# A change to a kernel

A Trainium2 kernel in Tile. Each change is traced through the code before it is run; then its result is given, and at the end why.

## The inputs

From the reference program:

~~~python
D_MODEL = 1024
BATCH = 1
SEQ = 2048
DEPTH = 2
N_MEM = 256
HEAD_DIM = 64
EPS = 1e-6
A_HEADS = 8
A_WIDTH = A_HEADS * HEAD_DIM
CHUNK = 128
POOL_WINDOWS = (2, 4, 8, 16)
B_GROUPS = len(POOL_WINDOWS)
B_GROUP_DIM = 128
B_WIDTH = B_GROUPS * B_GROUP_DIM
C_Q_HEADS = 8
C_KV_HEADS = 2
C_GROUP = C_Q_HEADS // C_KV_HEADS
C_Q_WIDTH = C_Q_HEADS * HEAD_DIM
C_KV_WIDTH = C_KV_HEADS * HEAD_DIM
WINDOW = 128
BLOCK = 128
D_WIDTH = 512
CONV_WIDTH = 31
M_HEADS = 4
M_WIDTH = M_HEADS * HEAD_DIM
OUT_WIDTH = A_WIDTH + B_WIDTH + M_WIDTH
EVEN_SIZES = (A_WIDTH, A_WIDTH, A_WIDTH, B_WIDTH, B_WIDTH, M_WIDTH, M_WIDTH)
ODD_SIZES = (C_Q_WIDTH, C_KV_WIDTH, C_KV_WIDTH, C_Q_WIDTH, D_WIDTH, D_WIDTH, D_WIDTH, M_WIDTH, M_WIDTH)
EVEN_IN = sum(EVEN_SIZES)
ODD_IN = sum(ODD_SIZES)
N_EVEN = (DEPTH + 1) // 2
N_ODD = DEPTH // 2
kernel_name = "hybrid_gmlp_pool_swa_conv_memory_trunk"
_first_inputs = setup_inputs
_narrow_inputs = setup_inputs
~~~

The reference program's inputs, by name, type and shape:

~~~text
x: float32 [1, 2048, 1024]
mem: float32 [1, 256, 1024]
norm_g: float32 [2, 1024]
mem_norm_g: float32 [1024]
w_mem_kv: float32 [2, 1024, 512]
m_qnorm: float32 [2, 64]
m_knorm: float32 [2, 64]
w_in_even: float32 [1, 1024, 3072]
w_out_even: float32 [1, 1280, 1024]
a_ln_g: float32 [1, 512]
a_ln_b: float32 [1, 512]
a_ws: float32 [1, 8, 128, 128]
a_bs: float32 [1, 8, 128]
b_w: float32 [1, 4, 128, 128]
b_scale: float32 [1, 512]
w_in_odd: float32 [1, 1024, 3328]
w_out_odd: float32 [1, 1280, 1024]
c_qnorm: float32 [1, 64]
c_knorm: float32 [1, 64]
c_sink: float32 [1, 8]
d_dw: float32 [1, 31, 512]
d_dw_b: float32 [1, 512]
d_ln_g: float32 [1, 512]
d_ln_b: float32 [1, 512]
d_pw: float32 [1, 512, 512]
~~~

## The kernel

This version passes the check below.

~~~python
from contextlib import ExitStack
import numpy as np
import concourse.bass as bass
import concourse.tile as tile
from concourse import mybir
from concourse.masks import make_identity
from concourse._compat import with_exitstack
F32 = mybir.dt.float32
F32R = mybir.dt.float32r
AF = mybir.ActivationFunctionType
ALU = mybir.AluOpType
AX = mybir.AxisListType
PSUM = bass.MemoryType.PSUM
P = 128
S = 2048
D = 1024
TB = 512
NB = S // TB
NT = TB // P
KC = D // P
EPS = 1e-6
NEG = -1e30
TAPS = 31
HALO = TAPS - 1
WINDOWS = (2, 4, 8, 16)
_KEPT = (("ng0", 8), ("ng1", 8), ("alng", 4), ("dwb", 4), ("dlg", 4), ("dlb", 4), ("sink", 8),
         ("mask", 256), ("invc", 64), ("bones", 2))
_ONCE = (("mg", 8), ("alnb", 4), ("bsc", 4), ("dw", 4 * TAPS), ("mq0", 64), ("mk0", 64), ("mq1", 64), ("mk1", 64),
         ("cq", 64), ("ck", 64))
_COLS = {}
def _layout(which, parts):
    off = 0
    for name, n in parts:
        _COLS[name] = (which, off, off + n)
        off += n
    return off
_NKEPT = _layout(0, _KEPT)
_NONCE = _layout(1, _ONCE)
@with_exitstack
def trunk(ctx: ExitStack, tc: tile.TileContext, x, mem, par, par1, wkv, w_v, w_cm0, w_kvc, w_cm1, w_o0, w_o1, awt, bw, dpw, abse, out):
    nc = tc.nc
    V, A, G, T = nc.vector, nc.scalar, nc.gpsimd, nc.tensor
    const = ctx.enter_context(tc.tile_pool(name="const", bufs=1))
    wp = ctx.enter_context(tc.tile_pool(name="wp", bufs=3))
    big = ctx.enter_context(tc.tile_pool(name="big", bufs=1))
    sb = ctx.enter_context(tc.tile_pool(name="sb", bufs=1))
    sm = ctx.enter_context(tc.tile_pool(name="sm", bufs=2))
    ps = ctx.enter_context(tc.tile_pool(name="ps", bufs=1, space=PSUM))
    def bank(tag, bufs):
        return ps.tile([P, TB], F32, tag=tag, name=tag, bufs=bufs)
    def mm_bank():
        return bank("mm", 2)
    def tr_bank():
        return bank("tr", 2)
    def sc_bank():
        return bank("sc", 2)
    def pv_bank():
        return bank("pv", 1)
    def short(dt=F32):
        return sb.tile([P, 528], dt, tag="u2", name="u2", bufs=4)
    def half(tag, bufs, dt=F32):
        return sb.tile([P, TB], dt, tag=tag, name=tag, bufs=bufs)
    def small(tag, n):
        return sm.tile([P, n], F32, tag=f"s{n}", name=tag, bufs={1: 6, 2: 6, 4: 8, 6: 2, 8: 10, 16: 4, 32: 2}[n])
    pc = const.tile([P, _NKEPT], F32, name="pc")
    nc.sync.dma_start(pc, par)
    once = sb.tile([P, D], F32, tag="row", name="once", bufs=4)
    nc.sync.dma_start(once[:, :_NONCE], par1)
    def par_of(name):
        t, a, b = _COLS[name]
        return (pc, once)[t][:, a:b]
    ident = const.tile([P, P], F32, name="ident")
    make_identity(nc, ident)
    nhalf = const.tile([P, 32], F32, name="nhalf")
    V.memset(nhalf, -0.5)
    ones = const.tile([P, 64], F32, name="ones")
    V.memset(ones, 1.0)
    xtail = const.tile([P, 4, HALO], F32, name="xtail")
    V.memset(xtail, 0.0)
    def hi_of(hi, raw):
        A.copy(hi, raw)
    def lo_of(eng, lo, raw, hi):
        eng.tensor_tensor(lo, raw, hi.bitcast(F32), op=ALU.subtract)
    def mm3(out, lh, ll, rh, rl, first, last):
        T.matmul(out, lhsT=lh, rhs=rh, start=first, stop=False)
        T.matmul(out, lhsT=lh, rhs=rl, start=False, stop=False)
        T.matmul(out, lhsT=ll, rhs=rh, start=False, stop=last)
    turns = [0]
    def wslot(src, n=1024):
        raw = wp.tile([P, 1024], F32, tag="wr", name="wr", bufs=2)[:, :n]
        hi = wp.tile([P, 1024], F32R, tag="wh", name="wh", bufs=3)[:, :n]
        lo = wp.tile([P, 1024], F32R, tag="wl", name="wl", bufs=3)[:, :n]
        nc.sync.dma_start(raw, src)
        hi_of(hi, raw)
        turns[0] += 1
        lo_of(V if turns[0] % 3 == 0 else G, lo, raw, hi)
        return hi, lo
    def view(pair, pat, **kw):
        return [t.rearrange(pat, **kw) for t in pair]
    def rsq(tag, src, n, mul):
        t = small(tag + "a", n)
        if mul is None:
            V.tensor_scalar(t, src, EPS, None, op0=ALU.add)
        else:
            V.tensor_scalar(t, src, mul, EPS, op0=ALU.mult, op1=ALU.add)
        r = small(tag + "b", n)
        G.tensor_tensor(r, t, nhalf[:, :n], op=ALU.pow)
        return r
    def normed(src, dst, gains):
        junk = sb.tile([P, D], F32, tag="pt", name="junk", bufs=2)
        ssq = small("nss", 1)
        A.activation(junk, src, AF.Square, accum_out=ssq)
        r = rsq("nrs", ssq, 1, 1.0 / D)
        A.activation(src, src, AF.Copy, scale=r)
        for j in range(2):
            tb = tr_bank()
            for i in range(4):
                c = (4 * j + i) * P
                T.transpose(tb[:, i * P:(i + 1) * P], src[:, c:c + P], ident)
            hi, lo = dst(j, 0), dst(j, 1)
            t = half("xt", 1)
            t3 = t.rearrange("p (k t) -> p k t", k=4)
            V.tensor_tensor(t3, tb.rearrange("p (k t) -> p k t", k=4),
                            gains[:, 4 * j:4 * j + 4].unsqueeze(2).to_broadcast([P, 4, P]), op=ALU.mult)
            hi_of(hi, t3)
            lo_of(V, lo, t3, hi)
    def xn_tile():
        return [big.tile([P, KC, TB], F32R, tag=t, name=t, bufs=1) for t in ("xnh", "xnl")]
    def row_tile():
        return sb.tile([P, D], F32, tag="p", name="x", bufs=4)
    wt = const.tile([P, 8, P], F32, name="wt")
    abias = const.tile([P, 4, P], F32, name="abias")
    bsc = const.tile([P, 4], F32, name="bsc")
    dwh = const.tile([P, 4, TAPS], F32, name="dwh")
    nsink = const.tile([P, 8], F32, name="nsink")
    gk = [const.tile([P, 64], F32, name=f"gk{i}") for i in range(3)]
    htail = const.tile([P, 4, HALO], F32, name="htail")
    ktail = const.tile([P, 3, P], F32R, name="ktail")
    vtail = const.tile([P, P], F32, name="vtail")
    mkv = [tc.dram_tile([2, P, TB], F32, name=f"mkv{l}") for l in range(2)]
    def prep_even():
        nc.sync.dma_start(wt, awt)
        nc.sync.dma_start(abias, abse)
        for h in range(8):
            G.affine_select(out=wt[:, h, :], in_=wt[:, h, :], pattern=[[1, P]], base=0,
                            channel_multiplier=-1, compare_op=ALU.is_ge, fill=0.0)
        pb = tr_bank()
        for h in range(8):
            T.matmul(pb[64 * (h % 2):64 * (h % 2) + 64, (h // 2) * P:(h // 2 + 1) * P],
                     lhsT=ones, rhs=wt[:, h, :], start=True, stop=True)
        for i in range(4):
            V.scalar_tensor_tensor(
                abias[:, i, :], pb[:, i * P:(i + 1) * P], par_of("alnb")[:, i:i + 1],
                abias[:, i, :], op0=ALU.mult, op1=ALU.add)
        V.tensor_scalar(bsc, par_of("bsc"), 0.5, None, op0=ALU.mult)
    def prep_odd():
        V.tensor_scalar(dwh.rearrange("p a b -> p (a b)"), par_of("dw"), 0.5, None, op0=ALU.mult)
        V.tensor_scalar(nsink, par_of("sink"), -1.0, None, op0=ALU.mult)
        V.tensor_tensor(gk[2], par_of("cq"), par_of("ck"), op=ALU.mult)
        V.memset(htail, 0.0)
        V.tensor_copy(ktail, htail.rearrange("p a b -> p (a b)")[:, :1].unsqueeze(2).to_broadcast([P, 3, P]))
        V.memset(vtail, 0.0)
    def prep_mem():
        memt = [[sb.tile([P, 4, 256], F32R, tag="p", name="p", bufs=4) for _ in range(2)] for _ in range(2)]
        hx = sb.tile([P, 4, HALO + TB], F32, tag="hx", name="hx", bufs=1).rearrange("p a b -> p (a b)")
        for mt in range(2):
            r = hx[:, mt * D:(mt + 1) * D]
            nc.sync.dma_start(r, mem[mt * P:(mt + 1) * P, :])
            normed(r, lambda j, i: memt[i][j][:, :, mt * P:(mt + 1) * P], par_of("mg"))
        for l in range(2):
            V.tensor_tensor(gk[l], par_of(f"mq{l}"), par_of(f"mk{l}"), op=ALU.mult)
            kv = sb.tile([P, 2, 2, 256], F32, tag="pt", name="kv", bufs=2)
            for hf in range(2):
                ws = [view(wslot(wkv[l, hf, q]), "p (k n) -> p k n", k=4) for q in range(2)]
                for mt in range(2):
                    pb = mm_bank()[:, :256]
                    ms = slice(mt * P, (mt + 1) * P)
                    for k in range(KC):
                        wh, wl = ws[k // 4]
                        mm3(pb, memt[0][k // 4][:, k % 4, ms], memt[1][k // 4][:, k % 4, ms],
                            wh[:, k % 4, :], wl[:, k % 4, :], k == 0, k == KC - 1)
                    if hf:
                        A.copy(kv[:, 1, mt, :], pb)
                    else:
                        mem_keys(l, mt, pb, kv[:, 0])
            nc.sync.dma_start(mkv[l].rearrange("a p m -> p a m"), kv.rearrange("p a b m -> p a (b m)"))
    def mem_keys(l, mt, pb, dst):
        sq = short()
        A.activation(sq[:, :256], pb, AF.Square)
        ss = small("mss", 4)
        V.tensor_reduce(ss, sq[:, :256].rearrange("p (h d) -> p h d", h=4), axis=AX.X, op=ALU.add)
        r = rsq("mrs", ss, 4, 1.0 / 64)
        kn = short()
        kv3 = kn[:, :256].rearrange("p (h d) -> p h d", h=4)
        V.tensor_tensor(kv3, pb.rearrange("p (h d) -> p h d", h=4),
                        r.unsqueeze(2).to_broadcast([P, 4, 64]), op=ALU.mult)
        V.tensor_tensor(kv3, kv3, gk[l].unsqueeze(1).to_broadcast([P, 4, 64]), op=ALU.mult)
        tb = tr_bank()
        for c in range(2):
            T.transpose(tb[:, c * P:(c + 1) * P], kn[:, c * P:(c + 1) * P], ident)
        A.copy(dst.rearrange("p c (t m) -> p c t m", t=2)[:, :, mt, :], tb[:, :256].rearrange("p (c m) -> p c m", c=2))
    lowr, high = slice(0, 64), slice(64, 128)
    def stack_keys(dst, src):
        for g, rows in enumerate((lowr, high)):
            for to in (lowr, high):
                A.copy(dst[to, g], src[rows])
            lo_of(V, dst[rows, 2], src[rows], dst[rows, g])
    def stack_queries(pb):
        qq = [half("q", 8, F32R) for _ in range(2)]
        for g, (rows, other) in enumerate(((lowr, high), (high, lowr))):
            A.copy(qq[g][rows], pb[rows])
            lo_of(V, qq[g][other], pb[rows], qq[g][rows])
        return qq
    def score(out, q, g, cols, keys):
        rows = (lowr, high)[g]
        T.matmul(out, lhsT=q[g][:, cols], rhs=keys[:, g], start=True, stop=False)
        T.matmul(out, lhsT=q[g][rows, cols], rhs=keys[rows, 2], start=False, stop=True)
    bg = []
    def pump(n):
        for _ in range(n):
            if bg:
                bg.pop(0)()
    def proj(xn, w_cm, unit, n_bg=2):
        wh, wl = view(wslot(w_cm[unit]), "p (k c) -> p k c", k=KC)
        pb = mm_bank()
        for k in range(KC):
            mm3(pb, wh[:, k, :], wl[:, k, :], xn[0][:, k, :], xn[1][:, k, :], k == 0, k == KC - 1)
        pump(n_bg)
        return pb
    def finish(y):
        hi = half("yh", 4, F32R)
        lo = half("yl", 4, F32R)
        hi_of(hi, y)
        lo_of(V, lo, y, hi)
        return hi, lo
    def gate(st, w_cm, unit):
        pb = proj(st["xn"], w_cm, unit)
        th = short()
        A.activation(th[:, :TB], pb, AF.Tanh, scale=0.5)
        y = half("gt", 6)
        V.scalar_tensor_tensor(y, th[:, :TB], 1.0, pb, op0=ALU.add, op1=ALU.mult)
        return y
    def queries(st, w_cm, units, heads, tag):
        qs = []
        sp = pv_bank()
        s4 = sp[:, :NT * heads].rearrange("p (t h) -> p t h", t=NT)
        for n, u in enumerate(units):
            pb = proj(st["xn"], w_cm, u)
            q = stack_queries(pb)
            sq = short()
            A.activation(sq[:, :TB], pb, AF.Square)
            for tt in range(NT):
                if heads == 8:
                    o = s4[:, tt, n:n + 5:4]
                else:
                    o = s4[:, tt, 2 * n:2 * n + 2]
                T.matmul(o, lhsT=sq[:, tt * P:(tt + 1) * P], rhs=par_of("bones"), start=True, stop=True)
            qs.append(q)
        t = small(tag + "a", NT * heads)
        V.tensor_scalar(t, sp[:, :NT * heads], 64 * EPS, None, op0=ALU.add)
        r = small(tag + "b", NT * heads)
        G.tensor_tensor(r, t, nhalf[:, :NT * heads], op=ALU.pow)
        return qs, r.rearrange("p (t h) -> p t h", t=NT)
    def p_tile():
        return sb.tile([P, 4, 256], F32, tag="p", name="p", bufs=4)
    def weigh(p, rd):
        for h in range(4):
            G.tensor_scalar(p[:, h, :], p[:, h, :], rd[:, h:h + 1], 1.0, op0=ALU.mult, op1=ALU.mult)
    def turn(p):
        pt = sb.tile([P, 2, 4, P], F32, tag="pt", name="pt", bufs=2)
        for m in range(2):
            tb = tr_bank()
            for h in range(4):
                T.transpose(tb[:, h * P:(h + 1) * P], p[:, h, m * P:(m + 1) * P], ident)
            dst = pt[:, m].rearrange("p h t -> p (h t)")
            if m == 0:
                A.copy(dst, tb)
            else:
                V.tensor_copy(dst, tb)
        return pt
    def mem_scores(km, qs, qr, tt):
        p = p_tile()
        mx = small("mmx", 4)
        banks = [sc_bank() for _ in range(2)]
        for n in range(2):
            for hh in range(2):
                score(banks[hh][:, n * 256:(n + 1) * 256], qs[n], hh, slice(tt * P, (tt + 1) * P), km[:, :, n, :])
        for hh in range(2):
            V.tensor_reduce(mx[:, hh:hh + 3:2], banks[hh].rearrange("p (n m) -> p n m", n=2), axis=AX.X, op=ALU.max)
        nb = small("mnb", 4)
        V.scalar_tensor_tensor(nb, mx, -1.0, qr[:, tt, :], op0=ALU.mult, op1=ALU.mult)
        den = small("mde", 4)
        for h in range(4):
            A.activation(p[:, h, :], banks[h % 2][:, (h // 2) * 256:(h // 2) * 256 + 256], AF.Exp,
                         bias=nb[:, h:h + 1], scale=qr[:, tt, h:h + 1], accum_out=den[:, h:h + 1])
        rd = small("mrd", 4)
        V.reciprocal(rd, den)
        weigh(p, rd)
        return p
    def mem_values(ys, vm, p, tt):
        pt = turn(p)
        pv = pv_bank()
        for h in range(4):
            for mt in range(2):
                T.matmul(pv[64 * (h % 2):64 * (h % 2) + 64, (h // 2) * P:(h // 2 + 1) * P],
                         lhsT=vm[:, mt, h * 64:(h + 1) * 64], rhs=pt[:, mt, h, :],
                         start=(mt == 0), stop=(mt == 1), skip_group_check=True)
        for n in range(2):
            yv = ys[n][:, tt * P:(tt + 1) * P]
            V.scalar_tensor_tensor(yv, pv[:, n * P:(n + 1) * P], 0.5, yv, op0=ALU.mult, op1=ALU.mult)
    def load_mem(l):
        km = sb.tile([P, 3, 2, 256], F32R, tag="km", name="km", bufs=1)
        vm = sb.tile([P, 2, 256], F32, tag="vm", name="vm", bufs=1)
        t = short()[:, :TB]
        nc.sync.dma_start(t, mkv[l][0])
        nc.sync.dma_start(vm.rearrange("p a b -> p (a b)"), mkv[l][1])
        stack_keys(km, t.rearrange("p (c m) -> p c m", c=2))
        return km, vm
    def memory(l, q, ys, fill):
        qs, qr = q
        km, vm = load_mem(l)
        ps_ = [None] * NT
        for tt in range(NT + 1):
            if tt < NT:
                ps_[tt] = mem_scores(km, qs, qr, tt)
            if tt > 0:
                mem_values(ys, vm, ps_[tt - 1], tt - 1)
            if tt < NT:
                fill(tt)
        return [finish(y) for y in ys]
    def load_xn(src, gains):
        xn = xn_tile()
        for tt in range(NT):
            r = row_tile()
            nc.sync.dma_start(r, src[tt * P:(tt + 1) * P, :])
            normed(r, lambda j, i: xn[i][:, 4 * j:4 * j + 4, tt * P:(tt + 1) * P], gains)
        return xn
    def out_steps(st, first, ys):
        rows = st["rows"]
        w_o = w_o1 if st["odd"] else w_o0
        n = len(ys)
        steps = []
        def step(hf, tt, ws):
            if not ws:
                ws.extend(view(wslot(w_o[hf, first // 2 + q]), "p (k n) -> p k n", k=2) for q in range(n // 2))
            cs = slice(hf * TB, (hf + 1) * TB)
            rs = slice(tt * P, (tt + 1) * P)
            pb = mm_bank()
            for j in range(n):
                wh, wl = ws[j // 2]
                mm3(pb, ys[j][0][:, rs], ys[j][1][:, rs], wh[:, j % 2, :], wl[:, j % 2, :], j == 0, j == n - 1)
            pump(2)
            V.tensor_tensor(rows[tt][:, cs], pb, rows[tt][:, cs], op=ALU.add)
        for hf in range(2):
            ws = []
            steps += [lambda hf=hf, tt=tt, ws=ws: step(hf, tt, ws) for tt in range(NT)]
        return steps
    def project_out(st, first, ys):
        for f in out_steps(st, first, ys):
            f()
    def start_rows(st, src):
        st["rows"] = [sb.tile([P, D], F32, tag="row", name="row", bufs=4) for _ in range(NT)]
        for tt in range(NT):
            nc.sync.dma_start(st["rows"][tt], src[tt * P:(tt + 1) * P, :])
    def store_rows(st, dst):
        for tt in range(NT):
            nc.sync.dma_start(dst[tt * P:(tt + 1) * P, :], st["rows"][tt])
    def pool_windows(st, df_, g):
        hx, b, w = st["hx"], st["b"], WINDOWS[g]
        pb = proj(st["xn"], w_cm0, 8 + g)
        A.copy(hx[:, g, HALO:], pb)
        n = TB + w - 2
        cur = short()
        lo = HALO + TB - n
        G.tensor_tensor(cur[:, :n], hx[:, g, lo:lo + n], hx[:, g, lo - 1:lo - 1 + n], op=ALU.add)
        step = 2
        while step < w:
            m = n - step
            nxt = short()
            G.tensor_tensor(nxt[:, :m], cur[:, step:step + m], cur[:, :m], op=ALU.add)
            cur, n, step = nxt, m, 2 * step
        V.tensor_copy(xtail[:, g, :], hx[:, g, TB:])
        df = hx[:, g, HALO:]
        n = 16 if b == 0 else 0
        if n:
            t16 = small("t16", n)
            V.tensor_tensor(t16, cur[:, :n], par_of("invc")[:, g * n:(g + 1) * n], op=ALU.mult)
            V.tensor_tensor(df[:, :n], t16, df[:, :n], op=ALU.subtract)
        V.scalar_tensor_tensor(df[:, n:], cur[:, n:TB], 1.0 / w, df[:, n:], op0=ALU.mult, op1=ALU.subtract)
        df_[g] = df
    def pool_map(st, g, df, wb):
        y = gate(st, w_cm0, 12 + g)
        hi = short(F32R)[:, :TB]
        lo = short(F32R)[:, :TB]
        hi_of(hi, df)
        lo_of(V, lo, df, hi)
        pv = pv_bank()
        mm3(pv, wb[0][:, g, :], wb[1][:, g, :], hi, lo, True, True)
        V.scalar_tensor_tensor(y, pv, bsc[:, g:g + 1], y, op0=ALU.mult, op1=ALU.mult)
        return finish(y)
    def sgu(st, i, xhs):
        y = gate(st, w_cm0, 4 + i)
        pv = pv_bank()
        for hh in range(2):
            for tt in range(NT):
                T.matmul(pv[64 * hh:64 * hh + 64, tt * P:(tt + 1) * P],
                         lhsT=xhs[tt][:, (2 * i + hh) * 64:(2 * i + hh + 1) * 64],
                         rhs=wt[:, 2 * i + hh, :], start=True, stop=True)
        t1 = short()[:, :TB]
        V.scalar_tensor_tensor(
            t1.rearrange("p (c t) -> p c t", c=NT), pv.rearrange("p (c t) -> p c t", c=NT),
            par_of("alng")[:, i:i + 1], abias[:, i, :].unsqueeze(1).to_broadcast([P, NT, P]),
            op0=ALU.mult, op1=ALU.add)
        pb = proj(st["xn"], w_cm0, i)
        V.scalar_tensor_tensor(t1, pb, 0.5, t1, op0=ALU.mult, op1=ALU.mult)
        V.tensor_tensor(y, t1, y, op=ALU.mult)
        return finish(y)
    def even(st, prepare):
        b, xn = st["b"], st["xn"]
        start_rows(st, x[b * TB:(b + 1) * TB, :])
        xhs = [half("xc", 4) for _ in range(NT)]
        for hf in range(2):
            ws = [view(wslot(w_v[hf, j]), "p (k n) -> p k n", k=4) for j in range(2)]
            for tt in range(NT):
                pb = mm_bank()[:, :256]
                ts = slice(tt * P, (tt + 1) * P)
                for k in range(KC):
                    wh, wl = ws[k // 4]
                    mm3(pb, xn[0][:, k, ts], xn[1][:, k, ts], wh[:, k % 4, :], wl[:, k % 4, :], k == 0, k == KC - 1)
                A.copy(xhs[tt][:, hf * 256:(hf + 1) * 256], pb)
                if hf:
                    standard(xhs[tt], xhs[tt])
        q = queries(st, w_cm0, (16, 17), 4, "qm")
        gm = [gate(st, w_cm0, 18 + n) for n in range(2)]
        if b == 0:
            prep_mem()
        hx = st["hx"] = sb.tile([P, 4, HALO + TB], F32, tag="hx", name="hx", bufs=1)
        V.tensor_copy(hx[:, :, :HALO], xtail)
        df = [None] * 4
        ym = memory(0, q, gm, lambda tt: pool_windows(st, df, tt))
        wb = view(wslot(bw, TB), "p (g d) -> p g d", g=4)
        yb = [pool_map(st, g, df[g], wb) for g in range(2)]
        project_out(st, 8, ym)
        yb += [pool_map(st, g, df[g], wb) for g in range(2, 4)]
        ya = [sgu(st, 0, xhs)]
        project_out(st, 4, yb)
        for i in range(1, 4):
            ya.append(sgu(st, i, xhs))
        prepare()
        project_out(st, 0, ya)
        store_rows(st, h1[b])
    def standard(pb, xh):
        bs = small("bst", 6)
        V.bn_stats(bs, pb)
        ag = small("bag", 2)
        V.bn_aggr(ag, bs)
        r = rsq("ars", ag[:, 1:2], 1, None)
        V.tensor_scalar(xh, pb, ag[:, 0:1], r, op0=ALU.subtract, op1=ALU.mult)
        return xh
    def glu(st, u):
        hx = st["hx"]
        pb = proj(st["xn"], w_cm1, 12 + u)
        th = short()
        A.activation(th[:, :TB], pb, AF.Tanh, scale=0.5)
        pa = proj(st["xn"], w_cm1, 8 + u)
        V.scalar_tensor_tensor(hx[:, u, HALO:], th[:, :TB], 1.0, pa, op0=ALU.add, op1=ALU.mult)
        V.tensor_copy(htail[:, u, :], hx[:, u, TB:])
        cv = half("xc", 4)
        st["conv"].append(cv)
        acc = bank("cv", 1)
        def tap(k):
            dst = cv if k == TAPS - 1 else acc
            src = hx[:, u, k:k + TB]
            w = dwh[:, u, k:k + 1]
            if k == 0:
                V.tensor_scalar(dst, src, w, par_of("dwb")[:, u:u + 1], op0=ALU.mult, op1=ALU.add)
            else:
                V.scalar_tensor_tensor(dst, src, w, acc, op0=ALU.mult, op1=ALU.add)
        bg.extend(lambda k=k: tap(k) for k in range(TAPS))
    def keys(st):
        xn, kt, va = st["xn"], st["kt"], st["va"]
        ws = [view(wslot(w_kvc[q]), "p (k n) -> p k n", k=4) for q in range(2)]
        for tt in range(NT):
            pb = mm_bank()
            ts = slice(tt * P, (tt + 1) * P)
            for k in range(KC):
                wh, wl = ws[k // 4]
                mm3(pb[:, :256], xn[0][:, k, ts], xn[1][:, k, ts], wh[:, k % 4, :], wl[:, k % 4, :],
                    k == 0, k == KC - 1)
            pump(2)
            ss = small("kss", 2)
            sq = short()
            for h in range(2):
                A.activation(sq[:, h * 64:h * 64 + 64], pb[:, h * 64:h * 64 + 64], AF.Square, accum_out=ss[:, h:h + 1])
            A.copy(va[:, 1 + tt, :], pb[:, P:2 * P])
            r = rsq("krs", ss, 2, 1.0 / 64)
            kn = sb.tile([P, P], F32, tag="kn", name="kn", bufs=1)
            for h in range(2):
                V.scalar_tensor_tensor(kn[:, h * 64:h * 64 + 64], pb[:, h * 64:h * 64 + 64], r[:, h:h + 1], gk[2],
                                       op0=ALU.mult, op1=ALU.mult)
            tb = tr_bank()
            T.transpose(tb[:, :P], kn, ident)
            stack_keys(kt[:, :, P + tt * P:P + (tt + 1) * P], tb[:, :P])
        V.tensor_copy(ktail, kt[:, :, TB:].bitcast(F32))
        V.tensor_copy(vtail, va[:, NT, :])
    def odd(st, prepare):
        b, xn = st["b"], st["xn"]
        start_rows(st, h1[b])
        hx = sb.tile([P, 4, HALO + TB], F32, tag="hx", name="hx", bufs=1)
        V.tensor_copy(hx[:, :, :HALO], htail)
        kt = sb.tile([P, 3, P + TB], F32R, tag="kt", name="kt", bufs=1)
        va = sb.tile([P, NT + 1, P], F32, tag="va", name="va", bufs=1)
        V.tensor_copy(kt[:, :, :P], ktail.bitcast(F32))
        V.tensor_copy(va[:, 0, :], vtail)
        st.update(hx=hx, kt=kt, va=va, conv=[])
        keys(st)
        glu(st, 0)
        q = queries(st, w_cm1, (0, 1, 2, 3), 8, "qc")
        gc = [gate(st, w_cm1, 4 + n) for n in range(4)]
        pps = [None] * NT
        for tt in range(NT + 1):
            if tt < NT:
                pps[tt] = swa_scores(st, q, tt)
            if tt > 0:
                swa_values(st, gc, pps[tt - 1], tt - 1)
            if tt < 3:
                glu(st, 1 + tt)
            elif tt == 3:
                qm = queries(st, w_cm1, (20, 21), 4, "qm")
        yc = [finish(y) for y in gc]
        gm = [gate(st, w_cm1, 22 + n) for n in range(2)]
        steps = out_steps(st, 0, yc)
        def fill(tt):
            for f in steps[2 * tt:2 * tt + 2]:
                f()
        ym = memory(1, qm, gm, fill)
        gd = [gate(st, w_cm1, 16 + u) for u in range(4)]
        hd = conv_norm(st)
        prepare()
        project_out(st, 8, ym)
        project_out(st, 4, conv_mix(st, hd, gd))
        store_rows(st, out[b * TB:(b + 1) * TB, :])
    def swa_scores(st, q, tt):
        qs, qr = q
        kt = st["kt"]
        k0 = P if st["b"] == 0 and tt == 0 else 0
        mask = par_of("mask")[:, k0:]
        pp = [p_tile(), p_tile()]
        if k0:
            for p in pp:
                G.memset(p[:, :, :k0], NEG)
        mx = small("cmx", 8)
        for n2 in range(2):
            banks = [sc_bank() for _ in range(2)]
            for i in range(2):
                n = 2 * n2 + i
                for g in range(2):
                    score(banks[g][:, i * 256 + k0:(i + 1) * 256], qs[n], g, slice(tt * P, (tt + 1) * P),
                          kt[:, :, tt * P + k0:tt * P + 256])
            for g in range(2):
                for i in range(2):
                    n = 2 * n2 + i
                    V.tensor_tensor_reduce(pp[g][:, n, k0:], banks[g][:, i * 256 + k0:(i + 1) * 256], mask, scale=1.0,
                                           scalar=-3e38, op0=ALU.add, op1=ALU.max,
                                           accum_out=mx[:, 4 * g + n:4 * g + n + 1])
        nb = small("cnb", 8)
        V.scalar_tensor_tensor(nb, mx, -1.0, qr[:, tt, :], op0=ALU.mult, op1=ALU.mult)
        V.tensor_tensor(nb, nb, nsink, op=ALU.min)
        es = small("ces", 8)
        V.tensor_tensor(es, par_of("sink"), nb, op=ALU.add)
        A.activation(es, es, AF.Exp)
        den = small("cde", 8)
        for g in range(2):
            for n in range(4):
                h = 4 * g + n
                A.activation(pp[g][:, n, :], pp[g][:, n, :], AF.Exp,
                             bias=nb[:, h:h + 1], scale=qr[:, tt, h:h + 1], accum_out=den[:, h:h + 1])
        V.tensor_tensor(den, den, es, op=ALU.add)
        rd = small("crd", 8)
        V.reciprocal(rd, den)
        for g in range(2):
            weigh(pp[g], rd[:, 4 * g:4 * g + 4])
        return pp
    def swa_values(st, ys, pp, tt):
        pts = [turn(pp[g]) for g in range(2)]
        pv = pv_bank()
        for m in range(2):
            for g in range(2):
                T.matmul(pv[64 * g:64 * g + 64, :], lhsT=st["va"][:, tt + m, 64 * g:64 * g + 64],
                         rhs=pts[g][:, m].rearrange("p h t -> p (h t)"), start=(m == 0), stop=(m == 1),
                         skip_group_check=True)
        for n in range(4):
            yv = ys[n][:, tt * P:(tt + 1) * P]
            V.scalar_tensor_tensor(yv, pv[:, n * P:(n + 1) * P], 0.5, yv, op0=ALU.mult, op1=ALU.mult)
    def conv_norm(st):
        pump(len(bg))
        cv = st["conv"]
        xhs = []
        for tt in range(NT):
            if tt % 2 == 0:
                pair = p_tile().rearrange("p h m -> p (h m)")
            tb = tr_bank()
            for u in range(4):
                T.transpose(tb[:, u * P:(u + 1) * P], cv[u][:, tt * P:(tt + 1) * P], ident)
            xhs.append(standard(tb, pair[:, (tt % 2) * TB:(tt % 2 + 1) * TB]))
        hd = []
        for u in range(4):
            tb = tr_bank()
            for tt in range(NT):
                T.transpose(tb[:, tt * P:(tt + 1) * P], xhs[tt][:, u * P:(u + 1) * P], ident)
            yy = short()
            A.activation(yy[:, :TB], tb, AF.Identity, scale=par_of("dlg")[:, u:u + 1], bias=par_of("dlb")[:, u:u + 1])
            th = short()
            A.activation(th[:, :TB], yy[:, :TB], AF.Tanh, scale=0.5)
            h = cv[u]
            V.scalar_tensor_tensor(h, th[:, :TB], 1.0, yy[:, :TB], op0=ALU.add, op1=ALU.mult)
            if u % 2 == 0:
                pair = [sb.tile([P, 4, 256], F32R, tag="p", name="p", bufs=4).rearrange("p h m -> p (h m)")
                        for _ in range(2)] if u == 0 else pair
            hi = half("q", 8, F32R)
            lo = pair[u // 2][:, (u % 2) * TB:(u % 2 + 1) * TB]
            hi_of(hi, h)
            lo_of(V, lo, h, hi)
            hd.append((hi, lo))
        return hd
    def conv_mix(st, hd, ys):
        ws = [view(wslot(dpw[q]), "p (k n) -> p k n", k=2) for q in range(2)]
        for u in range(4):
            pb = mm_bank()
            for k in range(4):
                us = slice(u * P, (u + 1) * P)
                wh, wl = ws[k // 2]
                mm3(pb, wh[:, k % 2, us], wl[:, k % 2, us], hd[k][0], hd[k][1], k == 0, k == 3)
            V.scalar_tensor_tensor(ys[u], pb, 0.25, ys[u], op0=ALU.mult, op1=ALU.mult)
        return [finish(y) for y in ys]
    h1 = [tc.dram_tile([TB, D], F32, name=f"h1_{b}") for b in range(NB)]
    order = [(0, 0), (0, 1), (1, 0), (0, 2), (1, 1), (0, 3), (1, 2), (1, 3)][:_STAGES]
    prep_even()
    prep_odd()
    xns = {0: load_xn(x[0:TB, :], par_of("ng0"))}
    for n, (is_odd, b) in enumerate(order):
        def prepare():
            if n + 1 < len(order):
                o2, b2 = order[n + 1]
                src = h1[b2] if o2 else x[b2 * TB:(b2 + 1) * TB, :]
                xns[n + 1] = load_xn(src, par_of("ng1" if o2 else "ng0"))
        st = dict(odd=is_odd, b=b, xn=xns.pop(n))
        (odd if is_odd else even)(st, prepare)
_STAGES = 8
_TC = dict(schedule_with_timeline_sim=True)
_INS = ["x", "mem", "par", "par1", "wkv", "w_v", "w_cm0", "w_kvc", "w_cm1", "w_o0", "w_o1", "awt", "bw", "dpw", "abse"]
def _cm_units(w, cols):
    u = w.reshape(KC, P, w.shape[1])[:, :, cols]
    u = u.reshape(KC, P, len(cols) // P, P)
    return np.ascontiguousarray(u.transpose(2, 1, 0, 3)).reshape(len(cols) // P, P, KC * P)
def _tm_slots(w, per):
    k, n = w.shape
    v = w.reshape(k // P // per, per, P, n).transpose(0, 2, 1, 3)
    return np.ascontiguousarray(v).reshape(k // P // per, P, per * n)
def _chan(v):
    return v.reshape(-1, P).T
def _rep(v):
    return np.broadcast_to(v.reshape(1, -1), (P, v.size))
def _lay_out(i):
    a = {}
    f = np.float32
    a["x"] = i["x"][0]
    a["mem"] = i["mem"][0]
    w0, w1 = i["w_in_even"][0], i["w_in_odd"][0]
    a["w_cm0"] = _cm_units(w0, np.r_[0:512, 1024:3072])
    a["w_v"] = np.stack([_tm_slots(w0[:, 512 + 256 * h:768 + 256 * h], 4) for h in range(2)])
    hp = np.concatenate([np.arange(64) + 64 * h for h in (0, 4, 1, 5, 2, 6, 3, 7)])
    a["w_cm1"] = _cm_units(w1, np.r_[hp, 768 + hp, 1280:3328])
    a["w_kvc"] = _tm_slots(w1[:, 512:768], 4)
    a["wkv"] = np.stack([[_tm_slots(w[:, 256 * h:256 * h + 256], 4) for h in range(2)] for w in i["w_mem_kv"]])
    rows1 = np.r_[hp, 512:1280]
    for n, w in (("w_o0", i["w_out_even"][0]), ("w_o1", i["w_out_odd"][0][rows1])):
        a[n] = np.stack([_tm_slots(w[:, h * TB:(h + 1) * TB], 2) for h in range(2)])
    a["awt"] = i["a_ws"][0].transpose(2, 0, 1)
    a["bw"] = i["b_w"][0].transpose(1, 0, 2).reshape(P, 4 * P)
    a["dpw"] = _tm_slots(i["d_pw"][0], 2)
    par = np.zeros((P, _NKEPT), f)
    par1 = np.zeros((P, _NONCE), f)
    def put(name, v):
        t, s, e = _COLS[name]
        (par, par1)[t][:, s:e] = v
    put("ng0", _chan(i["norm_g"][0]))
    put("ng1", _chan(i["norm_g"][1]))
    put("mg", _chan(i["mem_norm_g"]))
    for n, s in (("alng", "a_ln_g"), ("alnb", "a_ln_b"), ("bsc", "b_scale"), ("dwb", "d_dw_b"),
                 ("dlg", "d_ln_g"), ("dlb", "d_ln_b")):
        put(n, _chan(i[s][0]))
    put("dw", i["d_dw"][0].reshape(TAPS, 4, P).transpose(2, 1, 0).reshape(P, 4 * TAPS))
    put("sink", _rep(i["c_sink"][0]))
    for l in range(2):
        put(f"mq{l}", _rep(i["m_qnorm"][l]))
        put(f"mk{l}", _rep(i["m_knorm"][l]))
    put("cq", _rep(i["c_qnorm"][0]))
    put("ck", _rep(i["c_knorm"][0]))
    ab = np.broadcast_to(i["a_bs"][0].reshape(4, 2, 1, P), (4, 2, 64, P))
    a["abse"] = ab.transpose(1, 2, 0, 3).reshape(P, 4, P)
    q = np.arange(P)[:, None]
    kj = np.arange(2 * P)[None, :]
    rel = q + P - kj
    valid = (rel >= 0) & (rel < P)
    put("mask", np.where(valid, f(0), f(NEG)))
    inv = np.array([[1.0 / min(t + 1, w) for t in range(16)] for w in WINDOWS], f)
    put("invc", _rep(inv))
    put("bones", (np.arange(P)[:, None] // 64 == np.arange(2)[None, :]).astype(f))
    a["par"], a["par1"] = par, par1
    return {k: np.ascontiguousarray(v) for k, v in a.items()}
def kernel(**inputs):
    import concourse.bacc as _bacc
    from concourse.bass_utils import run_bass_kernel_spmd as _run
    laid = _lay_out({k: np.asarray(v) for k, v in inputs.items()})
    nc = _bacc.Bacc("TRN2", target_bir_lowering=False, num_devices=1)
    arrays, args = {}, []
    for name in _INS:
        a = laid[name]
        arrays[f"in_{name}_dram"] = a
        args.append(nc.dram_tensor(f"in_{name}_dram", a.shape, mybir.dt.from_np(a.dtype), kind="ExternalInput").ap())
    o = nc.dram_tensor("out_0_dram", (S, D), F32, kind="ExternalOutput").ap()
    with tile.TileContext(nc, **_TC) as tc:
        trunk(tc, *args, o)
    r = _run(nc, [arrays], core_ids=[0])
    return r.results[0]["out_0_dram"].reshape(1, S, D)
~~~

## The check

Each version is built for the chip and then run in the instruction-level simulator with its race detector on. The run must end, and the outputs must be finite and agree with the reference within bounds. A version can fail by a data race, a semaphore race, a deadlock, NaN or inf, wrong values, a read of memory that it has not written, or a refusal by the build. The simulator fills memory that was never written with NaN and refuses most reads of bytes that still belong to an earlier tile. Tile gives a tile its slot at its first write; tiles of one tag take their slots in the order in which the code first writes them, while other ready work may be reordered; a deadlock over slots is found when the kernel is built. The race detector takes semaphore waits and drains, with what follows from them, as order. Queue order serves between TensorE's matmuls and transposes, except in the row-tile case below; on another engine it does not order a compute instruction's write after an earlier compute instruction's read, whatever the distance. It also counts as data races, when nothing orders them, two engines on one PSUM bank and 32-partition quadrant, reads included; two matmuls from different row tiles of one tiling mode into one bank and quadrant; and two Pool instructions in which different Q7 cores both read or both write the same 16 partitions, the cores being counted from each operand's start partition. A wait on an engine's compute instruction covers its earlier compute instructions. Most reads of SBUF or PSUM bytes last written under another tensor's name are refused, padding included.

## Change 1, to the kernel above

~~~diff
--- before.py
+++ after.py
@@ -51,9 +51,9 @@
     def mm_bank():
         return bank("mm", 2)
     def tr_bank():
-        return bank("tr", 2)
+        return bank("tr", 4)
     def sc_bank():
-        return bank("sc", 2)
+        return bank("tr", 4)
     def pv_bank():
         return bank("pv", 1)
     def short(dt=F32):
@@ -65,7 +65,6 @@
     pc = const.tile([P, _NKEPT], F32, name="pc")
     nc.sync.dma_start(pc, par)
     once = sb.tile([P, D], F32, tag="row", name="once", bufs=4)
-    nc.sync.dma_start(once[:, :_NONCE], par1)
     def par_of(name):
         t, a, b = _COLS[name]
         return (pc, once)[t][:, a:b]
@@ -85,7 +84,7 @@
         T.matmul(out, lhsT=lh, rhs=rh, start=first, stop=False)
         T.matmul(out, lhsT=lh, rhs=rl, start=False, stop=False)
         T.matmul(out, lhsT=ll, rhs=rh, start=False, stop=last)
-    turns = [0]
+    turns, share = [0], [3]
     def wslot(src, n=1024):
         raw = wp.tile([P, 1024], F32, tag="wr", name="wr", bufs=2)[:, :n]
         hi = wp.tile([P, 1024], F32R, tag="wh", name="wh", bufs=3)[:, :n]
@@ -93,7 +92,7 @@
         nc.sync.dma_start(raw, src)
         hi_of(hi, raw)
         turns[0] += 1
-        lo_of(V if turns[0] % 3 == 0 else G, lo, raw, hi)
+        lo_of(V if turns[0] % share[0] == 0 else G, lo, raw, hi)
         return hi, lo
     def view(pair, pat, **kw):
         return [t.rearrange(pat, **kw) for t in pair]
@@ -139,6 +138,7 @@
     vtail = const.tile([P, P], F32, name="vtail")
     mkv = [tc.dram_tile([2, P, TB], F32, name=f"mkv{l}") for l in range(2)]
     def prep_even():
+        nc.sync.dma_start(once[:, :_NONCE], par1)
         nc.sync.dma_start(wt, awt)
         nc.sync.dma_start(abias, abse)
         for h in range(8):
@@ -242,38 +242,35 @@
         return y
     def queries(st, w_cm, units, heads, tag):
         qs = []
-        sp = pv_bank()
-        s4 = sp[:, :NT * heads].rearrange("p (t h) -> p t h", t=NT)
+        n_u = len(units)
+        r = small(tag, NT * heads).rearrange("p (t h) -> p t h", t=NT)
         for n, u in enumerate(units):
             pb = proj(st["xn"], w_cm, u)
-            q = stack_queries(pb)
+            qs.append(stack_queries(pb))
             sq = short()
             A.activation(sq[:, :TB], pb, AF.Square)
+            sp = pv_bank()[:, :2 * NT]
             for tt in range(NT):
-                if heads == 8:
-                    o = s4[:, tt, n:n + 5:4]
-                else:
-                    o = s4[:, tt, 2 * n:2 * n + 2]
-                T.matmul(o, lhsT=sq[:, tt * P:(tt + 1) * P], rhs=par_of("bones"), start=True, stop=True)
-            qs.append(q)
-        t = small(tag + "a", NT * heads)
-        V.tensor_scalar(t, sp[:, :NT * heads], 64 * EPS, None, op0=ALU.add)
-        r = small(tag + "b", NT * heads)
-        G.tensor_tensor(r, t, nhalf[:, :NT * heads], op=ALU.pow)
-        return qs, r.rearrange("p (t h) -> p t h", t=NT)
+                T.matmul(sp[:, 2 * tt:2 * tt + 2], lhsT=sq[:, tt * P:(tt + 1) * P], rhs=par_of("bones"),
+                         start=True, stop=True)
+            t = small("qss", 2 * NT)
+            V.tensor_scalar(t, sp, 64 * EPS, None, op0=ALU.add)
+            G.tensor_tensor(r[:, :, n:n + n_u + 1:n_u], t.rearrange("p (t g) -> p t g", t=NT),
+                            nhalf[:, :2 * NT].rearrange("p (t g) -> p t g", t=NT), op=ALU.pow)
+        return qs, r
     def p_tile():
         return sb.tile([P, 4, 256], F32, tag="p", name="p", bufs=4)
     def weigh(p, rd):
         for h in range(4):
             G.tensor_scalar(p[:, h, :], p[:, h, :], rd[:, h:h + 1], 1.0, op0=ALU.mult, op1=ALU.mult)
-    def turn(p):
+    def turn(p, second):
         pt = sb.tile([P, 2, 4, P], F32, tag="pt", name="pt", bufs=2)
         for m in range(2):
             tb = tr_bank()
             for h in range(4):
                 T.transpose(tb[:, h * P:(h + 1) * P], p[:, h, m * P:(m + 1) * P], ident)
             dst = pt[:, m].rearrange("p h t -> p (h t)")
-            if m == 0:
+            if m == 0 or second is A:
                 A.copy(dst, tb)
             else:
                 V.tensor_copy(dst, tb)
@@ -286,25 +283,26 @@
             for hh in range(2):
                 score(banks[hh][:, n * 256:(n + 1) * 256], qs[n], hh, slice(tt * P, (tt + 1) * P), km[:, :, n, :])
         for hh in range(2):
-            V.tensor_reduce(mx[:, hh:hh + 3:2], banks[hh].rearrange("p (n m) -> p n m", n=2), axis=AX.X, op=ALU.max)
+            V.tensor_reduce(mx[:, 2 * hh:2 * hh + 2], banks[hh].rearrange("p (n m) -> p n m", n=2), axis=AX.X, op=ALU.max)
         nb = small("mnb", 4)
         V.scalar_tensor_tensor(nb, mx, -1.0, qr[:, tt, :], op0=ALU.mult, op1=ALU.mult)
         den = small("mde", 4)
         for h in range(4):
-            A.activation(p[:, h, :], banks[h % 2][:, (h // 2) * 256:(h // 2) * 256 + 256], AF.Exp,
+            A.activation(p[:, h, :], banks[h // 2][:, (h % 2) * 256:(h % 2) * 256 + 256], AF.Exp,
                          bias=nb[:, h:h + 1], scale=qr[:, tt, h:h + 1], accum_out=den[:, h:h + 1])
         rd = small("mrd", 4)
         V.reciprocal(rd, den)
         weigh(p, rd)
         return p
     def mem_values(ys, vm, p, tt):
-        pt = turn(p)
+        pt = turn(p, V)
         pv = pv_bank()
-        for h in range(4):
+        for n in range(2):
             for mt in range(2):
-                T.matmul(pv[64 * (h % 2):64 * (h % 2) + 64, (h // 2) * P:(h // 2 + 1) * P],
-                         lhsT=vm[:, mt, h * 64:(h + 1) * 64], rhs=pt[:, mt, h, :],
-                         start=(mt == 0), stop=(mt == 1), skip_group_check=True)
+                for g in range(2):
+                    T.matmul(pv[64 * g:64 * g + 64, n * P:(n + 1) * P],
+                             lhsT=vm[:, mt, (2 * n + g) * 64:(2 * n + g + 1) * 64], rhs=pt[:, mt, 2 * g + n, :],
+                             start=(mt == 0), stop=(mt == 1), skip_group_check=True)
         for n in range(2):
             yv = ys[n][:, tt * P:(tt + 1) * P]
             V.scalar_tensor_tensor(yv, pv[:, n * P:(n + 1) * P], 0.5, yv, op0=ALU.mult, op1=ALU.mult)
@@ -514,21 +512,24 @@
         V.tensor_copy(va[:, 0, :], vtail)
         st.update(hx=hx, kt=kt, va=va, conv=[])
         keys(st)
-        glu(st, 0)
+        for u in range(3):
+            glu(st, u)
         q = queries(st, w_cm1, (0, 1, 2, 3), 8, "qc")
         gc = [gate(st, w_cm1, 4 + n) for n in range(4)]
         pps = [None] * NT
+        gm = []
         for tt in range(NT + 1):
             if tt < NT:
                 pps[tt] = swa_scores(st, q, tt)
             if tt > 0:
                 swa_values(st, gc, pps[tt - 1], tt - 1)
-            if tt < 3:
-                glu(st, 1 + tt)
-            elif tt == 3:
+            if tt < 1:
+                glu(st, 3)
+            elif tt == 1:
                 qm = queries(st, w_cm1, (20, 21), 4, "qm")
+            elif tt < 4:
+                gm.append(gate(st, w_cm1, 20 + tt))
         yc = [finish(y) for y in gc]
-        gm = [gate(st, w_cm1, 22 + n) for n in range(2)]
         steps = out_steps(st, 0, yc)
         def fill(tt):
             for f in steps[2 * tt:2 * tt + 2]:
@@ -582,7 +583,7 @@
             weigh(pp[g], rd[:, 4 * g:4 * g + 4])
         return pp
     def swa_values(st, ys, pp, tt):
-        pts = [turn(pp[g]) for g in range(2)]
+        pts = [turn(pp[g], A if g else V) for g in range(2)]
         pv = pv_bank()
         for m in range(2):
             for g in range(2):
@@ -635,9 +636,9 @@
         return [finish(y) for y in ys]
     h1 = [tc.dram_tile([TB, D], F32, name=f"h1_{b}") for b in range(NB)]
     order = [(0, 0), (0, 1), (1, 0), (0, 2), (1, 1), (0, 3), (1, 2), (1, 3)][:_STAGES]
+    xns = {0: load_xn(x[0:TB, :], par_of("ng0"))}
     prep_even()
     prep_odd()
-    xns = {0: load_xn(x[0:TB, :], par_of("ng0"))}
     for n, (is_odd, b) in enumerate(order):
         def prepare():
             if n + 1 < len(order):
@@ -645,8 +646,10 @@
                 src = h1[b2] if o2 else x[b2 * TB:(b2 + 1) * TB, :]
                 xns[n + 1] = load_xn(src, par_of("ng1" if o2 else "ng0"))
         st = dict(odd=is_odd, b=b, xn=xns.pop(n))
+        share[0] = _SHARE[is_odd]
         (odd if is_odd else even)(st, prepare)
 _STAGES = 8
+_SHARE = (3, 1000)
 _TC = dict(schedule_with_timeline_sim=True)
 _INS = ["x", "mem", "par", "par1", "wkv", "w_v", "w_cm0", "w_kvc", "w_cm1", "w_o0", "w_o1", "awt", "bw", "dpw", "abse"]
 def _cm_units(w, cols):
~~~

### Trace

1. The diff, hunk by hunk.
 - `tr_bank` goes to 4 slots and `sc_bank` now returns tag `tr`; tag `sc` is gone.
 - The `par1` DMA into `once` moves into `prep_even`.
 - `wslot` takes its modulus from `share[0]`.
 - `queries`: `r` (s16 or s32) is allocated first; each unit has its own `sp` in tag `pv`, a `qss` tile in s8, and a strided pow into `r`.
 - `turn` gets a second argument that picks the engine.
 - `mem_scores`: new columns of `mx` and new bank indices for the exp.
 - `mem_values`: new loop order and new `pt` index.
 - `odd`: three `glu` calls come before the queries, the fourth at tt=0; `qm` moves from tt=3 to tt=1; the `gm` gates move to tt=2 and 3.
 - `swa_values`: both copies of the g=1 turn are on ScalarE.
 - `load_xn` moves before the preps; `share[0] = _SHARE[is_odd]`.

2. PSUM space. Before: mm 2, tr 2, sc 2, pv 1, cv 1 = 8 banks. After: mm 2, tr 4, pv 1, cv 1 = 8. The Trainium skill gives 8 banks of 2 KiB per partition, and each tile is 512 fp32. It fits exactly.

3. Can the shared `tr` ring lock up? `swa_scores` writes two banks, reduces them into `pp`, then two more. `turn` takes two banks one after the other, each freed by its copy. `scores(tt)` needs the `p` slots (4) of `pps[tt-2]`, freed by the turns in `values(tt-2)`, which stand earlier in the code. In `mem_scores` the two banks are held until the exps read them, and those need `nb`, `qr` and slots for `p` and `den`. No bank is held for a later `tr` write.

4. Row tiles in a shared bank. `score` issues a K=128 matmul and then a K=64 one at rows 0 or 64. Within one tile all K=64 matmuls are for one g, since `banks[g]` separates them. Could a slot used by g=0 go next to g=1 with queue order alone? The release of the old tile waits for its VectorE or ScalarE reader, which itself waited for those matmuls. Ordered. The quoted reads cover only written columns: `k0:` ranges in swa, both 256 halves in memory, `tb[:, :P]` in `keys`.

5. `once`. First write: `nc.sync.dma_start(once[:, :_NONCE], par1)` in `prep_even`. First reads: `par_of("alnb")` in the same function, later in it. The moved `load_xn` reads `par_of("ng0")`, which is in `_KEPT`, hence in `pc`, written at the top; `ident` and `nhalf` are also written before. `load_xn` uses tags p, pt, tr, xt, s1, xnh and xnl, not `row`, so `once` still precedes the first `rows`. `rows[3]` waits for the last read of `once` in `prep_mem`; `prep_mem` reads no `rows`, so that wait ends.

6. `queries` indices. For n_u=2: n=0 gives `0:3:2` = {0,2}; n=1 gives `1:4:2` = {1,3}. For n_u=4: n=0 gives {0,4}, n=3 gives `3:8:4` = {3,7}. So the column is n + n_u·g. In the swa case this is 4g+n, which `h = 4 * g + n` uses. All columns are filled before the scores read them. `sp` has 8 columns, all written by four start=True matmuls that never accumulate, so cleared bits do no harm. The pow operands are all [128,4,2] in SBUF from partition 0: legal on Pool, same cores for each operand.

7. Memory heads: does the new order hold to the end? Column is now 2g+n, the real head 2n+g. `banks[hh]` block n goes to `mx[:, 2*hh + n]`: 2g+n. The exp for h reads `banks[h // 2]`, block h%2: g=h//2, n=h%2, the same. For h=1: bank 0, block 1, `qr` column 1 = unit 1, low half. `den` and `weigh` keep h. `mem_values` takes values of head `2 * n + g` with `pt[:, mt, 2 * g + n, :]`, into rows 64g and column block n, which is where `ys[n]` holds that head. Agreement in both the even and odd layers.

8. Accumulation in `mem_values`. On rows 0–63: n=0 mt=0 start, n=0 mt=1 add, then n=1 mt=0 start. The second start clears the bits of a finished group only. g=1 is in the other two quadrants. Per the Trainium skill the clearing region is bank × written quadrants, so interleaving g is harmless.

9. `qm` at tt=1: tag `q` has 8 slots and `qc` holds all 8 (4 units × 2) until `swa_scores` of tt=3. Is this a deadlock? The first writes of the `qm` tiles must wait for the reads of tt=2 and 3, which stand later in the code. What do the waiting writes hold? `pb` of unit 0 and `pb` of unit 1: both `mm` slots. Each unit's `sq`, `sp` and `t` depend only on `pb`, so tag `pv` (1 slot) passes sp0, sp1, then the `pv` of `values(1)`. Unit 1 needs the second mm slot, freed by the last `pa` of `glu(3)`. Two units fit exactly.

10. What do scores(2) and scores(3) need? `kt`, the `qc` tiles, `qr`, tag `tr`, tag `p`, s8. None is mm or u2. The p slots for scores(3) come from the turns in values(1); their `pt` slots come from the matmuls of values(0), and values(1) frees its own after sp1. s8 (10 slots): `qss` is freed by its pow. The gate at tt=2 waits for an mm slot, and with it its `th` and `gt`; neither scores(3) nor values(2) reads `gm`. So scores(3) finishes, `q` is freed, the `qm` copies run and mm is freed. This relies on ready work passing blocked work, as stated for this scheduler. It costs time; the wait has no cycle.

11. Tag `gt`, 6 slots: `gc` 4 + `gm` 2 = 6 live at once. `gd` follows after `finish` has read `gc`. Exactly enough. Unit numbers 20+2=22 and 20+3=23 match the removed `22 + n`.

12. `glu` ahead. `bg` is a FIFO: taps of u=0 finish before tap 0 of u=1, so the single `cv` bank changes owners in order. `hx[:, u]` is written before its taps are appended. `xc` has 4 slots for four `cv`, first written at tap 30; the even layer's `xhs` are done. `conv_norm` still begins with `pump(len(bg))`, so fewer or more pumps change nothing in the values.

13. `turn(p, second)`: `mem_values` passes V, swa passes V or A; every caller is updated. ScalarE reads PSUM and writes SBUF, legal. `wslot` with modulus 1000 sends almost all odd-layer differences to Pool, whose operands are SBUF. `_SHARE` is a module name defined before the call to `kernel`.

14. SBUF: no new tag; `qss` joins s8, and s16 and s32 keep their counts. No growth.

15. Weighing: no index, bank or ordering fault was found. The riskiest new access is the first write of the `qm` tiles in tag `q` while `qc` holds all 8 slots; it closes because `queries(st, w_cm1, (20, 21), 4, "qm")` has only two units for the two mm slots and `swa_scores` uses no mm bank. The next is the head permutation, closed by `rhs=pt[:, mt, 2 * g + n, :]`. The forecast is a pass, with a slot deadlock as the residual risk.

Verdict before the run: it passes the check (chance of passing: 83 in 100).

### Result

The version deadlocked.

~~~text
DeadlockException: Deadlock detected!
Tile vm_7241 (needed by I-7244, InstDMACopy from kernel.py::314) is waiting for a slot of tag 'vm' (without tag= or offset=, a tile's tag is its name) of pool 'sb' (bufs=1); all of that tag's slots are held by vm_5681.
Tile row_6793 (needed by I-6797, InstDMACopy from kernel.py::362) is waiting for a slot of tag 'row' (without tag= or offset=, a tile's tag is its name) of pool 'sb' (bufs=4); all of that tag's slots are held by row_4284, row_4285, row_4286, row_4287.
Tile va_8626 (needed by I-8628, InstTensorCopy from kernel.py::512) is waiting for a slot of tag 'va' (without tag= or offset=, a tile's tag is its name) of pool 'sb' (bufs=1); all of that tag's slots are held by va_4295.
Tile kt_8625 (needed by I-8627, InstTensorCopy from kernel.py::511) is waiting for a slot of tag 'kt' (without tag= or offset=, a tile's tag is its name) of pool 'sb' (bufs=1); all of that tag's slots are held by kt_4294.
Tile q_5306 (needed by I-5308, InstTensorCopy from kernel.py::211) is waiting for a slot of tag 'q' (without tag= or offset=, a tile's tag is its name) of pool 'sb' (bufs=8); all of that tag's slots are held by q_4738, q_4739, q_4787, q_4788, q_4836, q_4837, q_4885, q_4886.
Tile tr_5429 (needed by I-5430, InstMatmult from kernel.py::271) is waiting for a slot of tag 'tr' (without tag= or offset=, a tile's tag is its name) of pool 'ps' (bufs=4); all of that tag's slots are held by tr_5374, tr_5375, tr_5388, tr_5389.
Tile mm_5469 (needed by I-5470, InstMatmult from kernel.py::84) is waiting for a slot of tag 'mm' (without tag= or offset=, a tile's tag is its name) of pool 'ps' (bufs=2); all of that tag's slots are held by mm_5279, mm_5328.
Tile wr_5902 (needed by I-5905, InstDMACopy from kernel.py::92) is waiting for a slot of tag 'wr' (without tag= or offset=, a tile's tag is its name) of pool 'wp' (bufs=2); all of that tag's slots are held by wr_5724, wr_5896.
[cut]
~~~

## Trying a fix

Step 9 asks the right question, but its claim that `sq`, `sp` and `t` "depend only on `pb`" is false. Tile serializes two engines on one PSUM bank within one tile. The Square that fills `sq` follows `lo_of(V, ...)` in `stack_queries`, which reads `pb` and writes the blocked `q_5306`. So no Square, no `sp`, no first `qss`. `qss` and `cmx` share the ordered tag `s8`, so `cmx` of `swa_scores(2)` waits behind it. Its reductions cannot run and keep `tr_5374`, `tr_5375`, `tr_5388` and `tr_5389`. `tr_5429`, the turn in `swa_values(1)`, waits for them; `swa_scores(3)` waits for that turn's `p` slots, and only `swa_scores(3)` frees the eight `q` slots. `mm_5279` and `mm_5328` are the two `qm` projections. `elif tt == 1:` set this off. `qm` must follow `swa_scores(3)` in the code; the two gates need no `q` slot and can stay early.

~~~diff
--- before.py
+++ after.py
@@ -526,8 +526,8 @@
             if tt < 1:
                 glu(st, 3)
-            elif tt == 1:
+            elif tt < 3:
+                gm.append(gate(st, w_cm1, 21 + tt))
+            elif tt == 3:
                 qm = queries(st, w_cm1, (20, 21), 4, "qm")
-            elif tt < 4:
-                gm.append(gate(st, w_cm1, 20 + tt))
         yc = [finish(y) for y in gc]
         steps = out_steps(st, 0, yc)
~~~

The `qm` tiles are now first written after `swa_scores(3)` in the code, so each `q`, `s8`, `pv` and `mm` slot they need is freed by earlier code. The gates at tt=1 and tt=2 use units 22 and 23, and `gt` still holds 4 + 2 = 6 tiles. No pool grows. A second fault hidden behind the build error, in the shared `tr` ring or the head order, is the remaining risk; the trace's steps 4 and 7 hold. Chance of passing: 87 in 100.

The patched version passed the check.

The pass confirms that the cycle is gone with `qm` queried at tt=3; the patched version was not run on a chip. The patch cures the fault but gives up the early `qm`, while the two gates run one iteration sooner. The `p` slots are not the link that closes the cycle: the matmuls of `swa_scores(3)` free the `q` slots without them, but their `tr` tiles come after `tr_5429` in the code. "`qm` must follow `swa_scores(3)`" is too strong: by the code, `qm` placed after `swa_values(1)` leaves four free `tr` slots, enough for all score matmuls of `swa_scores(3)`, the last readers of `q`; this was not run. The printed messages name no `s8` tile; that link is read from the code, and the four held score banks agree with it. Issuing the `Square` before `stack_queries` is another place, untested.

## Why change 1 failed

Two rules decide the case. Accesses by two engines to one PSUM bank within one tile are ordered as the code writes them, reads included, by Tile's tracking. Within one tag, first writes keep code order, so free slots do not help a later tile. Before the change, `elif tt == 3:` placed both `qm` units after the last scores, so every reader of the full `q` tag came first.

On a chip. The build stops while the instructions are being ordered, so no program exists and nothing reaches a chip.

The trace in hindsight. Step 9 asked the right question, but did not check its answer against `stack_queries`, which stands before the `Square` and has VectorE read the same bank. The two-engine bank rule was available.

Step 10 listed s8 among the needs of the scores but tested only its ten slots: "`qss` is freed by its pow". The order of first writes was left out. Its reliance on ready work passing blocked work fails here: inside one tag the later tile may not pass, so "the wait has no cycle" is false.

Step 3's "No bank is held for a later `tr` write" is also false once the reduces cannot start. The four score banks of one `swa_scores` call then fill the whole tag, and the next `turn` finds none.

Step 9's count of two `mm` slots was right but did not decide the case, so step 15 was wrong to say that the `q` wait closes because two units fit them. The patched version closes it by code order instead.

To carry over. When a producer is moved ahead of the last reader of a full tag, assume its first tile blocked and follow what it stalls, such as later readers of the same PSUM bank on another engine, and every later first write in each tag it shares, even with slots free. Then ask whether the last reader can still run with the banks left.
